# A change to a kernel

A Trainium2 kernel in Tile. Each change is traced through the code before it is run; then its result is given, and at the end why.

## The inputs

From the reference program:

~~~python
D_MODEL = 1024
BATCH = 1
SEQ = 512
DEPTH = 2
GRID_W = 64
CTX_LEN = 256
N_MOD = 9
D_FF = ((8 * D_MODEL // 3 + 127) // 128) * 128
EPS = 1e-6
N_GROUPS = 4
GROUP_W = D_MODEL // N_GROUPS
MIX_W = N_GROUPS * GROUP_W
CONV_K = 31
LN_EPS = 1e-5
LRU_BLOCKS = 4
LRU_CONV_K = 4
LRU_C = 8.0
RWKV_HEAD = 64
RWKV_HEADS = GROUP_W // RWKV_HEAD
DECAY_LORA = 64
AAA_LORA = 64
GATE_LORA = 128
GN_EPS = 64e-5
QK_NOPE = 64
QK_ROPE = 32
V_HEAD = 64
MLA_HEADS = GROUP_W // V_HEAD
Q_LORA = 256
KV_LORA = 128
ROPE_BASE = 10000.0
Q_BLOCK = 128
SM_SCALE = (QK_NOPE + QK_ROPE) ** -0.5
A_COLS = 2 * GROUP_W
B_COLS = 2 * GROUP_W
C_COLS = 3 * GROUP_W + DECAY_LORA + AAA_LORA + GATE_LORA
D_COLS = Q_LORA + KV_LORA + QK_ROPE
IN_COLS = A_COLS + B_COLS + C_COLS + D_COLS
IN_SPLITS = (A_COLS, A_COLS + B_COLS, A_COLS + B_COLS + C_COLS)
RWKV_SPLITS = (GROUP_W, 2 * GROUP_W, 3 * GROUP_W, 3 * GROUP_W + DECAY_LORA,
               3 * GROUP_W + DECAY_LORA + AAA_LORA)
~~~

The reference program's inputs, by name, type and shape:

~~~text
x: float32 [1, 512, 1024]
c: float32 [1, 1024]
ctx: float32 [1, 256, 1024]
c_ctx: float32 [1024]
ada_w: float32 [2, 1024, 9216]
ada_b: float32 [2, 9216]
ffn1_w13: float32 [2, 1024, 5632]
ffn1_w2: float32 [2, 2816, 1024]
ffn2_w13: float32 [2, 1024, 5632]
ffn2_w2: float32 [2, 2816, 1024]
w_in: float32 [2, 1024, 2464]
w_out: float32 [2, 1024, 1024]
cv_dw_w: float32 [2, 31, 256]
cv_dw_b: float32 [2, 256]
cv_ln_g: float32 [2, 256]
cv_ln_b: float32 [2, 256]
lru_conv_w: float32 [2, 4, 256]
lru_conv_b: float32 [2, 256]
lru_wa: float32 [2, 2, 4, 64, 64]
lru_ba: float32 [2, 2, 256]
lru_wx: float32 [2, 2, 4, 64, 64]
lru_bx: float32 [2, 2, 256]
lru_lambda: float32 [2, 2, 256]
rwkv_mu_prev: float32 [2, 1024]
rwkv_mu_next: float32 [2, 1024]
rwkv_w0: float32 [2, 2, 256]
rwkv_w_up: float32 [2, 2, 64, 256]
rwkv_a0: float32 [2, 2, 256]
rwkv_a_up: float32 [2, 2, 64, 256]
rwkv_g_up: float32 [2, 128, 256]
rwkv_k_k: float32 [2, 256]
rwkv_k_a: float32 [2, 256]
rwkv_r_k: float32 [2, 4, 64]
rwkv_gn_g: float32 [2, 256]
rwkv_gn_b: float32 [2, 256]
mla_q_norm: float32 [2, 256]
mla_w_uq: float32 [2, 256, 384]
mla_kv_norm: float32 [2, 128]
mla_w_ukv: float32 [2, 128, 512]
final_norm: float32 [1024]
~~~

## The kernel

This version passes the check below. Parts that the changes do not touch are left out, as marked.

~~~python
import math
from contextlib import ExitStack, contextmanager, nullcontext
from itertools import chain
import concourse.bass as bass
import concourse.tile as tile
from concourse import mybir
from concourse._compat import with_exitstack
F32 = mybir.dt.float32
F32R = mybir.dt.float32r
AF = mybir.ActivationFunctionType
ALU = mybir.AluOpType
PSUM = bass.MemoryType.PSUM
D = 1024
NX = 512
NC = 256
NT = NX + NC
DEPTH = 2
DFF = 2816
EPS = 1e-6
LN_EPS = 1e-5
GN_EPS = 64e-5
SM_SCALE = 96.0 ** -0.5
EH = math.exp(-0.5)
CH = 64
BL = 16
MS = 4 * (BL * 64 + BL)
C_ID = 0
C_MO = 128
C_ML = C_MO + 256
C_I16 = C_ML + 128
C_RS = C_I16 + 256
C_RP = C_RS + 256
C_N = C_RP + 512
PROWS = [
# ... lines 35 to 40 left out
NPR = sum(n for _, n in PROWS)
ARGS = ["cst", "cc", "prm", "x", "ctx", "ada_w", "ffn1_w13", "ffn1_w2", "ffn2_w13", "ffn2_w2", "w_in", "w_rope", "w_out",
# ... lines 43 to 70 left out
def arrange(inp):
    import numpy as np
    a = {"cst": shape_constants()}
    L = DEPTH
# ... lines 75 to 102 left out
def fl(t):
    return t.rearrange("p a t -> p (a t)")
def dhalf(t, h):
    return bass.AP(tensor=t.tensor, offset=t.offset + h * MS, ap=[[64, 64], [2 * MS, 4], [1, 64]])
def ddiag(t):
    return bass.AP(tensor=t.tensor, offset=t.offset, ap=[[MS // 4, 32], [64, BL], [1, BL]])
def upto(g, blocks):
    for end in g:
        blocks -= end
        yield
        if not blocks:
            return
def some(g, n):
    for _ in g:
        for _ in range(n - 1):
            next(g, None)
        yield
def merge(*gens):
    end = object()
    while gens:
        gens = [g for g in gens if next(g, end) is not end]
def seg(t, s):
    return t if s is None else t[:, 128:384] if s == 0 else t.rearrange("p (b t) -> p b t", t=128)[:, 0::3, :]
def like(t, s):
    return t.rearrange("p (b t) -> p b t", t=128) if s == 1 else t
class Unit:
    def __init__(self, **k):
        self.__dict__.update(k)
class Stream:
    def __init__(self, name, n, i):
        self.name, self.n, self.i = name, n, i
        self.x = None
        self.segs = [0, 1] if n == NX else [None]
class Net:
    def __init__(self, ctx, tc, ins, out):
        self.tc, self.nc = tc, tc.nc
        self.ins, self.out = ins, out
        self.n = 0
        self.spl = 4
        self.pool_splits = False
        P = lambda name, bufs=1, **k: ctx.enter_context(tc.tile_pool(name=name, bufs=bufs, **k))
        self.cst = P("cst")
# ... lines 145 to 148 left out
        self.dz = [self.drm.tile([8, MS], F32, name=f"dz{i}") for i in range(6)]
        self.ndz = 0
        self.wide = self.alone = False
        self.held = {}
        self.resc = self.hold("resc", "right")
        self.psg = P("psg", 3, space=PSUM)
        self.wb = self.piece = None
        self.psm = P("psm", 1, space=PSUM)
        self.half = 0
        self.psc = P("psc", 1, space=PSUM)
        self.ps2 = P("ps2", 1, space=PSUM)
        self.sx = Stream("x", NX, 0)
        self.sc = Stream("ctx", NC, 1)
    def nm(self, s):
        self.n += 1
        return f"{s}_{self.n}"
    def hold(self, name, side="left"):
        self.held[name] = self.pool(name, side)
        return self.held[name].__enter__()
    def drop(self, *names):
        for name in names:
            self.held.pop(name).__exit__(None, None, None)
    def weights(self, side="left", raw=3, hi=2, lo=2):
        self.deepw = hi == 4
        self.wbufs = {"raw": raw, "whi": hi, "wlo": lo}
        self.wts = self.hold("wts", side)
    def pG(self):
        return self.psg.tile([128, 512], F32, tag="g", name=self.nm("pg"))
    def pM(self, h=None):
        if self.wide:
            return self.pG()
        if h is None:
            h = self.half = 1 - self.half
        return self.psm.tile([128, 512], F32, tag=f"m{h}", name=self.nm("pm"))
    def pC(self):
        return self.psc.tile([128, 512], F32, tag="c", name=self.nm("pc"))
    def p2(self):
        return self.ps2.tile([128, 1024], F32, tag="t", name=self.nm("pt"))
    def pool(self, name, side="left"):
        return self.tc.tile_pool(name=self.nm(name), bufs=1, side=side, reuse_waits="tile")
    def setup(self):
        nc = self.nc
        self.c = self.cst.tile([128, C_N], F32, name="cst")
        self.ident = self.c[:, C_ID:C_ID + 128]
        def ones(name, v, block=False):
            t = self.cst.tile([128, 128], F32, name=name)
            if block:
                nc.vector.memset(t, 0.0)
                nc.vector.memset(t[0:64, 0:64], v)
                nc.vector.memset(t[64:128, 64:128], v)
            else:
                nc.vector.memset(t, v)
            return t
        self.on = ones("on", 1.0)
        self.bo = ones("bo", 1.0, True)
        def cvec(name, v):
            t = self.cst.tile([128, 1], F32, name=name)
            nc.vector.memset(t, v)
            return t
# ... lines 208 to 210 left out
        self.svf = [self.cst.tile([128, 2, 64], F32, name=f"svf{d}") for d in range(2)]
        self.hfin = self.cst.tile([128, 4], F32, name="hfin")
        self.kTc = self.cst.tile([96, 4, NC], F32, name="kTc")
        self.vtc = self.cst.tile([128, 2, 256], F32, name="vtc")
        with self.pool("ld") as ld:
            cv = ld.tile([128, 16], F32, name="cv")
            nc.sync.dma_start(out=cv, in_=self.ins["cc"])
            nc.sync.dma_start(out=self.ident, in_=self.ins["cst"][:, 0:128])
            th = ld.tile([128, 16], F32, name="cth")
            nc.scalar.activation(out=th, in_=cv, func=AF.Tanh, scale=0.5)
            nc.vector.scalar_tensor_tensor(out=cv, in0=th, scalar=1.0, in1=cv, op0=ALU.add, op1=ALU.mult)
            self.cT = self.cst.tile([128, 8, 32], F32, name="cT")
# ... lines 223 to 225 left out
        self.P, self.M = [], []
    def constants(self):
        nc = self.nc
        nc.sync.dma_start(out=self.c[:, 128:], in_=self.ins["cst"][:, 128:])
        with self.pool("ld") as ld:
            zt = ld.tile([128, MS // 16], F32, name="zero")
            nc.gpsimd.memset(zt, 0.0)
            for t in self.dz:
                nc.sync.dma_start(out=bass.AP(tensor=t.tensor, offset=t.offset, ap=[[MS // 16, 128], [1, MS // 16]]), in_=zt)
    def load(self, S):
        S.xx = (self.res if S.i == 0 else self.resc).tile([128, 8, S.n], F32, name=S.name)
        S.x = [S.xx[:, c, :] for c in range(8)]
        src = self.ins[S.name].rearrange("(c p) n -> p c n", p=128)
        for c in range(0, 8, 2):
            self.nc.sync.dma_start(out=S.xx[:, c:c + 2, :], in_=src[:, c:c + 2, :])
    def params(self, l):
        nc = self.nc
        at = self.par.tile([128, NPR + 80], F32, name=f"pr{l}")
        nc.sync.dma_start(out=at, in_=self.ins["prm"][l])
        pt, bt = at, at[:, NPR:]
        off, o = {}, 0
        for name, n in PROWS:
            off[name] = o
            o += n
        pr = {"bt": bt}
        V = nc.vector
        def g(name, i=0, n=1):
            return pt[:, off[name] + i:off[name] + i + n]
        pr["g"] = g
        d = self.par.tile([128, 64], F32, name=f"der{l}")
        q = 0
        def new(n):
            nonlocal q
            q += n
            return d[:, q - n:q]
        for key, name, n in (("hba", "lru_ba", 4), ("hbx", "lru_bx", 4), ("hw0", "rwkv_w0", 4), ("ha0", "rwkv_a0", 4),
                             ("hka", "rwkv_k_a", 2), ("hlg", "cv_ln_g", 2), ("hlb", "cv_ln_b", 2)):
            pr[key] = new(n)
            V.tensor_scalar(out=pr[key], in0=g(name, 0, n), scalar1=0.5, scalar2=None, op0=ALU.mult)
        pr["c0"] = new(8)
        V.tensor_tensor(out=pr["c0"], in0=g("rwkv_mu_prev", 0, 8), in1=g("rwkv_mu_next", 0, 8), op=ALU.add)
        V.tensor_scalar(out=pr["c0"], in0=pr["c0"], scalar1=-1.0, scalar2=1.0, op0=ALU.mult, op1=ALU.add)
        pr["ka1"] = new(2)
        V.tensor_scalar(out=pr["ka1"], in0=pr["hka"], scalar1=-1.0, scalar2=1.0, op0=ALU.mult, op1=ALU.add)
        lam = g("lru_lambda", 0, 4)
        e, m = new(4), new(4)
        pr["s4"], pr["n4"] = new(4), new(4)
        V.tensor_scalar(out=m, in0=lam, scalar1=-1.0, scalar2=0.0, op0=ALU.mult, op1=ALU.max)
        V.scalar_tensor_tensor(out=e, in0=m, scalar=2.0, in1=lam, op0=ALU.mult, op1=ALU.add)
        nc.scalar.activation(out=e, in_=e, func=AF.Exp, scale=-1.0)
        nc.scalar.activation(out=e, in_=e, func=AF.Ln, bias=1.0)
        V.tensor_tensor(out=e, in0=e, in1=m, op=ALU.add)
        V.tensor_scalar(out=pr["s4"], in0=e, scalar1=4.0, scalar2=None, op0=ALU.mult)
        V.tensor_scalar(out=pr["n4"], in0=e, scalar1=-4.0, scalar2=None, op0=ALU.mult)
        dw = self.par.tile([128, 62], F32, name=f"dw{l}")
        V.tensor_scalar(out=dw, in0=g("cv_dw_w", 0, 62), scalar1=0.5, scalar2=None, op0=ALU.mult)
        pr["dw"] = dw
        self.P.append(pr)
    def ada(self, l):
        nc = self.nc
        mod = self.par.tile([128, 72, 2], F32, name=f"mod{l}")
        sc = self.par.tile([128, 40, 2], F32, name=f"msc{l}")
        sh = lambda i: (lambda c, s: mod[:, i * 8 + c, s:s + 1])
        dv = lambda o: (lambda c, s: sc[:, o + c, s:s + 1])
        self.M.append({"sh": [sh(0), sh(3), sh(6)], "sc": [dv(0), dv(8), dv(16)], "g": [dv(24), sh(5), dv(32)]})
        derived = {1: (0, 1.0, 1.0), 4: (8, 1.0, 1.0), 7: (16, 1.0, 1.0), 2: (24, 0.5, 0.0), 8: (32, 0.5, 0.0)}
        for i0, n in ((0, 2), (2, 1), (3, 2), (5, 1), (6, 2), (8, 1)):
            nj = n * 2
            pa = self.aps()
            for k in range(8):
                for h in range(n):
                    w = self.araw()
                    c0 = (i0 + h) * 1024
                    self.piece = nc.sync.dma_start(out=w, in_=self.ins["ada_w"][l, k * 128:(k + 1) * 128, c0:c0 + 1024]).ins
                    with self.tc.high_priority():
                        for j in range(h * 2, h * 2 + 2):
                            nc.tensor.matmul(pa[j * 32:(j + 1) * 32, :], self.cT[:, k, :], w[:, (j % 2) * 512:(j % 2) * 512 + 512],
                                             start=(k == 0), stop=(k == 7))
                    yield False
            if len(self.P) == l:
                self.params(l)
            row = self.araw()[:, 0:512]
            nc.scalar.copy(out=row[0:nj * 32], in_=pa[0:nj * 32])
            pt = self.aps()
            R = nj * 32
            for i in range(4):
                nc.tensor.transpose(pt[:, i * 128:i * 128 + R], row[0:R, i * 128:(i + 1) * 128], self.ident[0:R, 0:R])
            src = pt.rearrange("p (i j s) -> p i j s", i=4, s=32)
            dst = mod[:, i0 * 8:(i0 + n) * 8, :].rearrange("p (j i) s -> p i j s", i=4)
            b = self.P[l]["bt"][:, i0 * 8:(i0 + n) * 8].rearrange("p (j i) -> p i j", i=4)
            for s in range(2):
                nc.vector.tensor_tensor(out=dst[:, :, :, s], in0=src[:, :, 0:nj, s], in1=b, op=ALU.add)
            for i in range(i0, i0 + n):
                if i in derived:
                    o, a, c = derived[i]
                    nc.vector.tensor_scalar(out=sc[:, o:o + 8, :], in0=mod[:, i * 8:i * 8 + 8, :], scalar1=a, scalar2=c, op0=ALU.mult, op1=ALU.add)
            yield True
    def colsum(self, ones, tiles, N, ps=None):
        ps = self.pM() if ps is None else ps
        for i, t in enumerate(tiles):
            self.nc.tensor.matmul(ps[:, 0:N], ones, t[:, 0:N], start=(i == 0), stop=(i == len(tiles) - 1))
        return ps
    def root(self, r, sums, n, eps):
        if eps is None:
            self.nc.vector.tensor_scalar(out=r, in0=sums, scalar1=1e-24, scalar2=None, op0=ALU.max)
            self.nc.scalar.activation(out=r, in_=r, func=AF.Sqrt)
        else:
            self.nc.scalar.activation(out=r, in_=sums, func=AF.Sqrt, scale=1.0 / n, bias=eps)
        self.nc.vector.reciprocal(out=r, in_=r)
    def rstd(self, tiles, N, groups, n, eps, tag="r", h=None):
# ... lines 336 to 339 left out
        sums = ps[:, 0:nb * G]
# ... lines 341 to 343 left out
        r = self.small.tile([128, 8], F32, tag=tag, name=self.nm("r"), bufs=2)[:, 0:nb * G]
# ... lines 345 to 350 left out
    def meansq(self, pool, S, s, bank=None):
        nc, N = self.nc, NC
        T = lambda tag, bufs=1: pool.tile([128, N], F32, tag=tag, name=self.nm(tag), bufs=bufs)
        sqs, accs = [], [T("nacc", 3) for _ in range(2)]
# ... lines 355 to 366 left out
    def norm(self, pool, hs, l, i, S, bank=None):
        nc = self.nc
        M, st = self.M[l], S.i
        for s in S.segs:
            rs = self.meansq(pool, S, s, bank)
            for c in range(8):
                t = like(pool.tile([128, NC], F32, tag="nt", name=self.nm("nt"), bufs=2), s)
                hi, lo = [seg(hs[c][:, q, :], s) for q in range(2)]
                nc.vector.scalar_tensor_tensor(out=t, in0=seg(S.x[c], s), scalar=M["sc"][i](c, st), in1=like(rs, s), op0=ALU.mult, op1=ALU.mult)
                nc.scalar.activation(out=hi, in_=t, func=AF.Identity, bias=M["sh"][i](c, st))
                nc.vector.scalar_tensor_tensor(out=lo, in0=t, scalar=M["sh"][i](c, st), in1=hi.bitcast(F32), op0=ALU.add, op1=ALU.subtract)
            yield
    def htiles(self, pool, S):
        return [pool.tile([128, 2, S.n], F32R, tag="h", name=self.nm("h"), bufs=8) for _ in range(8)]
    def loadw(self, src, new=None):
        _, nk, ncol = src.shape
        raw = (new or self.wtile)("raw", F32)
        self.nc.sync.dma_start(out=raw[:, 0:nk * ncol].rearrange("p (k c) -> p k c", k=nk), in_=src)
        return self.splitw(raw, nk, ncol, new)
    def wtile(self, tag, dt):
        return self.wts.tile([128, 1024], dt, tag=tag, name=self.nm(tag), bufs=self.wbufs[tag])
    def rawtile(self):
        return self.wtile("raw", F32)
    def splitw(self, raw, nk, ncol, new=None):
        nc = self.nc
        hi, lo = [(new or self.wtile)(t, F32R) for t in ("whi", "wlo")]
        n = nk * ncol
        nc.scalar.copy(out=hi[:, 0:n], in_=raw[:, 0:n])
        self.spl += 1
        eng = nc.gpsimd if self.spl % 3 == 0 or self.pool_splits else nc.vector
        with self.tc.high_priority():
            eng.tensor_tensor(out=lo[:, 0:n], in0=raw[:, 0:n], in1=hi[:, 0:n].bitcast(F32), op=ALU.subtract)
        return hi[:, 0:n].rearrange("p (k c) -> p k c", k=nk), lo[:, 0:n].rearrange("p (k c) -> p k c", k=nk)
    def gemm(self, W, c0, m, hs, N, ps=None, s=None, first=True, last=True):
        ps = self.pG() if ps is None else ps
        nk = len(hs)
        todo = [(0, k, q) for k in range(nk) for q in range(2)] + [(1, k, 0) for k in range(nk)]
        for i, (w, k, q) in enumerate(todo):
            self.nc.tensor.matmul(seg(ps[0:m, 0:N], s), W[w][:, k, c0:c0 + m], seg(hs[k][:, q, 0:N], s), start=(first and i == 0), stop=(last and i == len(todo) - 1))
        return ps
    def gemms(self, Ws, hs, S):
        out = [self.pG() if i < 2 else self.pM() for i in range(len(Ws))]
        for s in S.segs:
            for W, ps in zip(Ws, out):
                self.gemm(W, 0, 128, hs, S.n, ps, s)
        return out
    def split(self, dst, src, N):
        nc = self.nc
        nc.scalar.copy(out=dst[:, 0, 0:N], in_=src[:, 0:N])
        nc.vector.tensor_tensor(out=dst[:, 1, 0:N], in0=src[:, 0:N], in1=dst[:, 0, 0:N].bitcast(F32), op=ALU.subtract)
    def addx(self, S, m, ps, gate, s=None):
        x = seg(S.x[m], s)
        with self.tc.high_priority():
            self.nc.vector.scalar_tensor_tensor(out=x, in0=seg(ps[:, 0:S.n], s), scalar=gate(m, S.i), in1=x, op0=ALU.mult, op1=ALU.add)
    @contextmanager
    def hidden(self, S, side="left"):
        with self.pool("fh", side) as hp, self.pool("fw", side) as fp:
            yield Unit(hp=hp, fp=fp, hs=self.htiles(hp, S))
    def ffn(self, *a):
        for _ in self.ffn_groups(*a):
            pass
    def ffn_groups(self, l, w13, w2, i, S, f, between=None, after=iter(())):
        nc, N = self.nc, S.n
        w13, w2 = self.ins[w13][l], self.ins[w2][l]
        j0, ready = 0, []
        for nj in (4, 4, 4, 4, 4, 2) if S.i else (2, 2, 4, 4, 4, 4, 2) if l == 0 and i == 0 else (2, 4, 4, 4, 4, 4):
            hid = []
            for j in range(j0, j0 + nj):
                with self.tc.issue_after(self.piece) if l == 0 and i == 0 and S.i == 0 and j in (1, 2) else nullcontext():
                    Ws = [self.loadw(w13[o + i]) for i in range(j, j + (2 if j == 0 and self.deepw else 1)) for o in (0, DFF // 128)] if not ready else []
                ready = ready or (self.gemms(Ws, f.hs, S) if j == 0 else [self.gemm(W, 0, 128, f.hs, N) for W in Ws])
                pg, pu = ready.pop(0), ready.pop(0)
                with self.tc.high_priority():
                    t = f.fp.tile([128, N], F32, tag="ft", name=self.nm("ft"), bufs=2)
                    nc.scalar.activation(out=t, in_=pg[:, 0:N], func=AF.Tanh, scale=0.5)
                    nc.vector.scalar_tensor_tensor(out=t, in0=t, scalar=1.0, in1=pg[:, 0:N], op0=ALU.add, op1=ALU.mult)
                    nc.vector.scalar_tensor_tensor(out=t, in0=pu[:, 0:N], scalar=0.5, in1=t, op0=ALU.mult, op1=ALU.mult)
                    hd = f.fp.tile([128, 2, N], F32R, tag="hid", name=self.nm("hid"), bufs=4)
                    self.split(hd, t, N)
                hid.append(hd)
                if between is not None:
                    next(between, None)
            gate = self.M[l]["g"][i]
            for s in S.segs if j0 + nj == DFF // 128 else [None]:
                for mb in range(4):
                    W = self.loadw(w2[mb][:, j0:j0 + nj, :])
                    for m in range(2):
                        self.addx(S, mb * 2 + m, self.gemm(W, m * 128, 128, hid, N, None, s), gate, s)
                if j0 + nj == DFF // 128:
                    next(after, None)
            j0 += nj
            yield
    def frame(self, S, a):
        N = S.n
        cp = self.hold("mc", a)
        self.rkv = [cp.tile([128, 2, N], F32, name=self.nm("rkv")) for _ in range(4)]
        self.wa = cp.tile([128, N], F32, name=self.nm("wa"))
        self.sg = cp.tile([128, N], F32, name=self.nm("sg"))
        ap = self.hold("abd", a)
        self.z = [ap.tile([128, N + 30], F32, name=self.nm("z")) for _ in range(2)]
        self.xv = [ap.tile([128, N], F32, name=self.nm("xv")) for _ in range(2)]
        self.gb = [ap.tile([128, N], F32, name=self.nm("gb")) for _ in range(2)]
        self.cq = [ap.tile([128, N], F32, name=self.nm("cq")) for _ in range(2)]
        self.ckv = ap.tile([128, N], F32, name=self.nm("ckv"))
        self.kr = ap.tile([32, N], F32, name=self.nm("kr"))
        self.ac = [ap.tile([128, N], F32, name=self.nm("ac")) for _ in range(2)]
    def mix(self, l, S, out, f=None, hs=None):
        pr = self.P[l]
        N = S.n
        wide = f is not None
        a, b = ("left", "right") if wide else ("right", "left")
        if hs is None:
            self.frame(S, a)
        if wide:
            with self.pool("wk", a) as wp:
                self.winproj_c(l, S, f.hs, wp, out, pr)
                self.winproj(l, S, f.hs, wp, out, pr)
            self.taps(S, pr)
            self.drop("wts", "fh", "resc")
            with self.pool("rw", b) as wp:
                self.wb = self.pG()
                rw = self.rwkv(l, S, wp, out, pr, 4)
                self.wide = self.alone = True
                ro = self.rwkv_out(l, S, wp, pr, rw)
                with ExitStack() as keep:
                    self.others(l, S, out, pr, a, keep, ro)
                    self.drop("abd")
                    self.wide = False
                    f.hs = self.htiles(self.hold("fh", a), S)
                    f.wn = self.hold("wn", a)
                    for _ in ro:
                        pass
                self.alone, self.wb = False, None
            return
        side = a if S.i else b
        if hs is None:
            hs = self.htiles(self.hold("wh", side), S)
            with self.pool("wn", side) as wp:
                for _ in self.norm(wp, hs, l, 1, S, self.pM):
                    pass
        with self.pool("wk", side) as wp:
            self.winproj_c(l, S, hs, wp, out, pr)
            self.winproj(l, S, hs, wp, out, pr)
        self.drop("wh")
        if out:
            self.taps(S, pr)
        with ExitStack() as keep:
            self.others(l, S, out, pr, a, keep)
        self.drop("abd")
        with self.pool("rw", a) as wp:
            rw = self.rwkv(l, S, wp, out, pr, 3 if S.i else 4)
            if out:
                for _ in self.rwkv_out(l, S, wp, pr, rw):
                    pass
        self.drop("mc")
    def others(self, l, S, out, pr, side, keep, first=iter(())):
        if self.wide:
            ap, bank = self.hold("aw", side), self.pG()
            self.araw = lambda: ap.tile([128, 1024], F32, tag="aw", name=self.nm("aw"), bufs=3)
            self.aps = lambda: bank
            for _ in self.rest:
                pass
        with self.pool("yo", side) as yp:
            with ExitStack() as pools:
                mp = pools.enter_context(self.pool("mla", side))
                m = self.mla(l, S, mp, yp, out, pr)
                if self.wide:
                    for _ in m:
                        pass
                    m = iter(())
                    pools.pop_all().close()
                with self.pool("lru", side) as wp:
                    r = self.lru(l, S, wp, out, pr)
                    if self.wide:
                        merge(chain(m, r))
                    else:
                        merge(m, r)
            if not out:
                return
            op = keep.enter_context(self.pool("ow", "left" if side == "right" else "right"))
            bufs = {"raw": 2, "whi": 3, "wlo": 3} if self.wide else {"raw": 3, "whi": 5, "wlo": 5}
            self.ow = lambda tag, dt: op.tile([128, 512], dt, tag=tag, name=self.nm(tag), bufs=bufs[tag])
            self.conv(l, S, pr)
            with self.pool("y2", side) as yp:
                parts = [(3, self.my)]
                for grp, ts in ((1, self.gb), (0, self.ac)):
                    ys = []
                    for t in ts:
                        yt = self.ysplit(S, yp, 4)
                        self.split(yt, t, S.n)
                        ys.append(yt)
                    parts.append((grp, ys))
                wide, self.wide = self.wide, False
                next(first, None)
                self.wide = wide
                self.wout(l, parts, S)
        if "aw" in self.held:
            self.drop("aw")
    def ysplit(self, S, pool, bufs):
        return pool.tile([128, 2, S.n], F32R, tag="ys", name=self.nm("ys"), bufs=bufs)
    def wout(self, l, parts, S, s=None):
        w, end = self.ins["w_out"][l], len(parts) - 1
        for mb in range(4):
            Ws = [self.loadw(w[grp][mb], self.ow) for grp, _ in parts]
            ps = [self.pG(), self.pG()] if self.alone else self.p2().rearrange("p (i n) -> p i n", i=2)
            for i in range(2):
                o = ps[i] if self.alone else ps[:, i, :]
                for n, (W, (_, ys)) in enumerate(zip(Ws, parts)):
                    self.gemm(W, i * 128, 128, ys, S.n, o, s, n == 0, n == end)
                self.addx(S, mb * 2 + i, o, self.M[l]["g"][1], s)
    def projector(self, l, S, hs, wp, nw=5, nr=2):
        w_in = self.ins["w_in"][l]
        return (lambda c0: self.gemm(self.loadw(w_in[c0 // 128]), 0, 128, hs, S.n),
                lambda name: wp.tile([128, S.n + 3], F32, tag="ww", name=self.nm(name), bufs=nw),
                lambda name: wp.tile([128, S.n], F32, tag="wr", name=self.nm(name), bufs=nr))
    def winproj_c(self, l, S, hs, wp, out, pr):
        nc, V, N = self.nc, self.nc.vector, S.n
        g = pr["g"]
        self.pool_splits = S.i == 0
        proj, W_, R_ = self.projector(l, S, hs, wp)
        w_in = self.ins["w_in"][l]
        first = self.gemms([self.loadw(w_in[8 + c]) for c in range(4 if self.deepw else 2)], hs, S) if len(S.segs) > 1 else []
        for c in range(8):
            if not out and c in (0, 1, 7):
                continue
            ps = first.pop(0) if first else proj(1024 + c * 128)
            up = W_("up")
            V.memset(up[:, 0:1], 0.0)
            V.memset(up[:, N + 1:N + 2], 0.0)
            nc.scalar.copy(out=up[:, 1:N + 1], in_=ps[:, 0:N])
            sh = W_("sh")
            nc.scalar.activation(out=sh[:, 0:N], in_=ps[:, 0:N], func=AF.Identity, scale=pr["c0"][:, c:c + 1])
            V.scalar_tensor_tensor(out=sh[:, 0:N], in0=up[:, 0:N], scalar=g("rwkv_mu_prev", c), in1=sh[:, 0:N], op0=ALU.mult, op1=ALU.add)
            dst = self.rkv[c // 2][:, c % 2, :] if c < 6 else (self.wa if c == 6 else self.sg)
            V.scalar_tensor_tensor(out=dst, in0=up[:, 2:N + 2], scalar=g("rwkv_mu_next", c), in1=sh[:, 0:N], op0=ALU.mult, op1=ALU.add)
            if c == 6:
                nc.scalar.activation(out=dst[0:64], in_=dst[0:64], func=AF.Tanh)
            if c == 7:
                nc.scalar.activation(out=dst, in_=dst, func=AF.Tanh, scale=0.5)
                V.tensor_scalar(out=dst, in0=dst, scalar1=0.5, scalar2=0.5, op0=ALU.mult, op1=ALU.add)
        k, kk = self.rkv[1], self.rkv[3]
        for p in range(2):
            V.tensor_scalar(out=kk[:, p, :], in0=k[:, p, :], scalar1=g("rwkv_k_k", p), scalar2=None, op0=ALU.mult)
            sq = R_("ksq")
            nc.scalar.activation(out=sq, in_=kk[:, p, :], func=AF.Square)
            self.root(sq, self.colsum(self.bo, [sq], N)[:, 0:N], 1, None)
            V.tensor_tensor(out=kk[:, p, :], in0=kk[:, p, :], in1=sq, op=ALU.mult)
        self.pool_splits = False
    def winproj(self, l, S, hs, wp, out, pr, nw=5, nr=2):
        nc, V, N = self.nc, self.nc.vector, S.n
# ... lines 617 to 680 left out
    def rotcols(self, w):
        nc = self.nc
        for o in (0, 16):
            nc.vector.tensor_scalar(out=w[:, :, 32 + o:40 + o], in0=w[:, :, o + 8:o + 16], scalar1=-1.0, scalar2=None, op0=ALU.mult)
            nc.vector.tensor_copy(out=w[:, :, 40 + o:48 + o], in_=w[:, :, o:o + 8])
    def taps(self, S, pr):
        V, N = self.nc.vector, S.n
        for j in range(31):
            for c in range(2):
                z, ac = self.z[c][:, j:j + N], self.ac[c]
                w = pr["dw"][:, j * 2 + c:j * 2 + c + 1]
                if j == 0:
                    V.tensor_scalar(out=ac, in0=z, scalar1=w, scalar2=pr["g"]("cv_dw_b", c), op0=ALU.mult, op1=ALU.add)
                else:
                    V.scalar_tensor_tensor(out=ac, in0=z, scalar=w, in1=ac, op0=ALU.mult, op1=ALU.add)
    def conv(self, l, S, pr):
        nc, V, N = self.nc, self.nc.vector, S.n
        ds, sqs = self.ac, []
        ps = self.colsum(self.on, ds, N)
        for c, ac in enumerate(ds):
# ... lines 701 to 711 left out
    def lru(self, l, S, wp, out, pr):
        nc, V, N = self.nc, self.nc.vector, S.n
        W = wp.tile([128, 8, 128], F32, name=self.nm("lw"))
        nc.sync.dma_start(out=W, in_=self.ins["lru_w"][l])
        T = lambda tag: wp.tile([128, N], F32, tag=tag, name=self.nm(tag), bufs=2)
# ... lines 717 to 746 left out
    def mla(self, l, S, wp, yp, out, pr):
        nc, V, N = self.nc, self.nc.vector, S.n
# ... lines 749 to 752 left out
        wkv = wp.tile([128, 4, 2, 64], F32, name=self.nm("wkv"))
        nc.sync.dma_start(out=wkv, in_=self.ins["ukv_w"][l])
        if out:
            wuq = wp.tile([128, 8, 128], F32, name=self.nm("wuq"))
            nc.sync.dma_start(out=wuq[:, :, 0:96], in_=self.ins["uq_w"][l].rearrange("p k h c -> p (k h) c"))
            self.rotcols(wuq[:, :, 64:128])
        vt = wp.tile([128, 4, 256], F32, name=self.nm("vt")) if isx else self.vtc
# ... lines 760 to 766 left out
        for h0 in (0, 2):
            kTs, qTs = [], []
            for h in (h0, h0 + 1):
                kT = wp.tile([96, N], F32, tag="kT", name=self.nm("kT"), bufs=2) if isx else self.kTc[:, h, :]
# ... lines 771 to 778 left out
                qT = wp.tile([96, N], F32, tag="qT", name=self.nm("qT"), bufs=2)
# ... lines 780 to 782 left out
                if isx:
                    nc.scalar.copy(out=qT[0:64], in_=ps[0:64, 0:N])
                    t1 = wp.tile([128, nk * 128], F32, tag="p", name=self.nm("r1"), bufs=2)[:, 0:N]
# ... lines 786 to 795 left out
            for qb in range(nb):
                pts = []
                for h, kT, qT in zip((h0, h0 + 1), kTs, qTs):
                    pt = wp.tile([128, nk, 128], F32, tag="pt", name=self.nm("pt"), bufs=2)
# ... lines 800 to 804 left out
                    st = wp.tile([128, 4], F32, tag="st", name=self.nm("st"), bufs=4)
                    p = wp.tile([128, n], F32, tag="p", name=self.nm("p"), bufs=2)
# ... lines 807 to 828 left out
    def rwkv(self, l, S, wp, out, pr, deep):
        nc, V, ins, N = self.nc, self.nc.vector, self.ins, S.n
        g = pr["g"]
        r, k, v, kk = self.rkv
        wau = wp.tile([128, 2, 2, 256], F32, name=self.nm("wau"))
        nc.sync.dma_start(out=wau, in_=ins["up_w"][l])
        yt = bs = None
        if out:
            yt, bs = [wp.tile([128, 2, N], F32, name=self.nm(t)) for t in ("yt", "bs")]
        nch = N // CH
        self.nu, self.nch, self.lta = deep, nch, [None, None]
        self.batch = S.i == 0 and self.wb is None
        us, seen = [], set()
        for b0 in range(0, nch, 2):
            for d in range(2):
                b = b0 if d == 0 else nch - 2 - b0
                us.append(Unit(i=len(us), S=S, wp=wp, pr=pr, wau=wau, bs=bs, yt=yt, out=out, d=d, b=b, fresh=b not in seen,
                               first=b0 == 0, last=b0 == nch - 2))
                seen.add(b)
        stages = [(self.rw_elem,)] + ([(self.rw_sub, self.rw_lev)] if deep == 3 else [(self.rw_sub,), (self.rw_lev,)]) + [(self.rw_chain,)]
        n, m = len(us), len(stages)
        for i in range(n + m - 1):
            merge(*[self.urgent(chain(*[f(us[i - j]) for f in stages[j]]), j) for j in range(m - 1, -1, -1) if 0 <= i - j < n])
        return yt, bs
    def urgent(self, g, j):
        while True:
            with self.tc.high_priority(100 * j):
                try:
                    next(g)
                except StopIteration:
                    return
            yield
    def rwkv_out(self, l, S, wp, pr, rw):
        nc, V, ins, N = self.nc, self.nc.vector, self.ins, S.n
        g = pr["g"]
        v = self.rkv[2]
        yt, bs = rw
        n = NC
        full = {"raw": ["lq0", "lq1"], "whi": ["bk0", "bk1"], "wlo": ["lq2", "bk2"]} if self.nu == 3 else \
            {"raw": ["lq0", "lq1", "lq2"], "whi": ["bk0", "bk1", "lq3"], "wlo": ["bk2", "wr2", "bk3"]}
        gup = wp.tile([128, 256], F32, name=self.nm("gup"))
        nc.sync.dma_start(out=gup, in_=ins["g_up"][l])
        yo = [wp.tile([128, 2, N], F32R, tag=f"wr{p}", name=self.nm("ys"), bufs=1) for p in range(2)]
        for s in S.segs:
            ring = {"raw": ["lq0"], "whi": ["lq1", "bk0"], "wlo": ["bk1"]} if s == 0 else full
            def ow(tag, dt):
                ring[tag].append(ring[tag].pop(0))
                return wp.tile([128, 512], dt, tag=ring[tag][-1], name=self.nm(tag), bufs=1)
            of = lambda t: like(t[:, 0:n if s is not None else N], s)
            def sums(w, t):
                ps = self.pM(s)
                nc.tensor.matmul(of(ps), w, t, start=True, stop=True)
                return of(ps)
            for p in range(2):
                y, b = seg(yt[:, p, :], s), seg(bs[:, p, :], s)
                sq = wp.tile([128, n if s is not None else N], F32, tag="e3" if s is not None or N == n else f"wr{self.nu - 1}", name=self.nm("gsq"), bufs=1)
                V.scalar_tensor_tensor(out=y, in0=sums(self.bo, y), scalar=-1.0 / 64, in1=y, op0=ALU.mult, op1=ALU.add)
                nc.scalar.activation(out=of(sq), in_=y, func=AF.Square)
                rs = self.rstd([sq], n if s is not None else N, 2, 64, self.vgn, "rg%s" % s, s)
                V.scalar_tensor_tensor(out=y, in0=y, scalar=g("rwkv_gn_g", p), in1=of(rs), op0=ALU.mult, op1=ALU.mult)
                V.tensor_tensor(out=b, in0=sums(self.bo, b), in1=seg(v[:, p, :], s), op=ALU.mult)
                V.scalar_tensor_tensor(out=y, in0=y, scalar=g("rwkv_gn_b", p), in1=b, op0=ALU.add, op1=ALU.add)
                V.tensor_tensor(out=y, in0=y, in1=sums(gup[:, p * 128:(p + 1) * 128], seg(self.sg, s)), op=ALU.mult)
                hi, lo = [seg(yo[p][:, q, :], s) for q in range(2)]
                nc.scalar.copy(out=hi, in_=y)
                V.tensor_tensor(out=lo, in0=y, in1=hi.bitcast(F32), op=ALU.subtract)
            yield
            if not self.alone:
                self.ow = ow
            self.wout(l, [(2, yo)], S, s)
    def slot(self, u, shape, tag, bufs):
        return u.wp.tile(shape, F32, tag=f"{tag}{u.i % bufs}", name=self.nm(tag), bufs=1)
    def rw_elem(self, u):
# ... lines 902 to 904 left out
        r, k, v, kk = self.rkv
        N = 2 * CH
        S = slice(b * CH, b * CH + N)
        T = lambda tag: wp.tile([128, 2, N], F32, tag=tag, name=self.nm(tag), bufs=2 if self.wb is not None and tag in ("lw", "ta") else 1)
        U = lambda tag, bufs: self.slot(u, [128, 4, 128], tag, bufs)
# ... lines 910 to 928 left out
        cs, e3 = T("cs"), T("e3")
# ... lines 930 to 943 left out
        u.pc = wp.tile([128, 4], F32, tag="pc", name=self.nm("pc"), bufs=self.nu)
# ... lines 945 to 950 left out
        for h in range(2):
            R = slice(h * 64, h * 64 + 64)
# ... lines 953 to 964 left out
        for p in range(2):
# ... lines 966 to 970 left out
            Q = slice(p * 2, p * 2 + 2)
            H = [slice(h * 64, h * 64 + 64) for h in range(2)]
            for rows in (0, 1):
                for h in range(2):
                    R = H[h if rows == 0 else 1 - h]
                    V.tensor_tensor(out=lq[R, Q] if rows == 0 else wr[R, Q, 0:ny, H[h]], in0=pv[R, :, 0:ny, H[h]],
                                    in1=mo[R, 0:ny].unsqueeze(1).to_broadcast([64, 2, ny, 64]), op=ALU.mult)
                if rows == 0 and p == 1:
                    u.d1 = self.drm.tile([8, MS], F32, tag="lt", name=self.nm("dl"), bufs=3)
# ... lines 980 to 1001 left out
    def gates(self, u, half):
        nc, d, pr, n = self.nc, u.d, u.pr, 4 * CH
        t = self.lta[d] = u.wp.tile([128, 2, 2, n], F32, tag=f"lta{d}", name=self.nm("lta"), bufs=1)
        for q, bias in enumerate(("hw0", "ha0")):
            ps = self.pM(0)
            for p in range(2):
                nc.tensor.matmul(ps[:, p * n:(p + 1) * n], u.wau[:, d, q, p * 128:(p + 1) * 128], self.wa[:, half * n:(half + 1) * n], start=True, stop=True)
            for p in range(2):
                nc.scalar.activation(out=t[:, q, p, :], in_=ps[:, p * n:(p + 1) * n], func=AF.Tanh, scale=0.5, bias=pr[bias][:, d * 2 + p:d * 2 + p + 1])
    def rw_sub(self, u):
        nc, V = self.nc, self.nc.vector
        wp, d = u.wp, u.d
        z = wp.tile([32, BL, BL], F32, tag="bz", name=self.nm("bz"), bufs=1)
        t = wp.tile([32, 64], F32, tag="bt", name=self.nm("bt"), bufs=1)
        nc.gpsimd.tensor_tensor(out=z, in0=self.c[0:32, C_I16:C_I16 + 256].rearrange("p (i j) -> p i j", i=BL), in1=u.u, op=ALU.subtract)
        for k in (range(BL - 2, 0, -1) if d == 0 else range(1, BL - 1)):
            I, J = (slice(0, k), slice(k + 1, BL)) if d == 0 else (slice(k + 1, BL), slice(0, k))
# ... lines 1019 to 1026 left out
        zt = wp.tile([32, BL, BL], F32, tag="zt", name=self.nm("zt"), bufs=1)
# ... lines 1028 to 1035 left out
    def rw_lev(self, u):
# ... lines 1037 to 1045 left out
        for h in range(2):
            R = slice((1 - h) * 64, (1 - h) * 64 + 64)
# ... lines 1048 to 1050 left out
        x, e = u.x, wp.tile([128, 4, 64], F32, tag="ee", name=self.nm("ee"), bufs=1)
        L = u.lq[:, :, 0, :]
        QH = [(q, slice(h * 64, h * 64 + 64)) for q in range(4) for h in range(2)]
        def each(f):
            ps = self.pM(1)[:, 0:256].rearrange("p (q t) -> p q t", q=4)
            for q, H in QH:
                f(ps[H, q, :], q, H)
            return ps
# ... lines 1059 to 1065 left out
        A, B = (slice(0, 32), slice(32, 64)) if d == 0 else (slice(32, 64), slice(0, 32))
        PA, PB = [[slice(h * 64 + t.start, h * 64 + t.stop) for h in range(2)] for t in (A, B)]
        for I, O, a, b, s, t in ((PA, PB, L, x, B, A), (PB, PA, e, xt, A, B)):
# ... lines 1069 to 1078 left out
    def rw_chain(self, u):
# ... lines 1080 to 1082 left out
        HS = [slice(h * 64, h * 64 + 64) for h in range(2)]
# ... lines 1084 to 1090 left out
        for c in order:
# ... lines 1092 to 1097 left out
            w = wp.tile([128, 128], F32, tag="w", name=self.nm("w"), bufs=1)
# ... lines 1099 to 1109 left out
            PH = [(p, H) for p in range(2) for H in HS]
# ... lines 1111 to 1127 left out
    def finish(self, pool, f):
        nc, S = self.nc, self.sx
        bt = self.P[0]["bt"]
        for s in S.segs:
            rs = self.meansq(f.fp, S, s)
            for c in range(8):
                t = like(pool.tile([128, NC], F32, tag="fo", name=self.nm("fo"), bufs=8), s)
                nc.vector.scalar_tensor_tensor(out=t, in0=seg(S.x[c], s), scalar=bt[:, 72 + c:73 + c], in1=like(rs, s), op0=ALU.mult, op1=ALU.mult)
                nc.sync.dma_start(out=seg(self.out[c * 128:(c + 1) * 128, :], s), in_=t)
            yield
    def run(self):
        sx, sc = self.sx, self.sc
        done = lambda g: [None for _ in g]
        self.setup()
        with self.hidden(sx) as f:
            self.weights("left", 4, 3, 3)
            with self.pool("aw", "right") as ap:
                self.araw = lambda: ap.tile([128, 1024], F32, tag="aw", name=self.nm("aw"), bufs=8)
                self.aps = self.pM
                a0 = self.ada(0)
                for i in range(8):
                    next(a0)
                self.load(sx)
                next(x for x in a0 if x)
                done(self.norm(f.fp, f.hs, 0, 0, sx))
                todo = some(upto(a0, 1), 5)
                def feed():
                    while True:
                        next(todo, None)
                        yield
                hx = Unit()
                def after():
                    yield from self.norm(f.fp, hx.hs, 0, 1, sx)
                ff = self.ffn_groups(0, "ffn1_w13", "ffn1_w2", 0, sx, f, feed(), after())
                next(ff)
                done(todo)
                with self.tc.issue_after(self.piece):
                    self.load(sc)
                def early():
                    yield from some(upto(a0, 2), 2)
                    with self.tc.issue_after(self.piece):
                        self.params(1)
                with self.hidden(sc) as fc:
                    todo = early()
                    done(self.norm(fc.fp, fc.hs, 0, 0, sc))
                    self.ffn(0, "ffn1_w13", "ffn1_w2", 0, sc, fc, feed())
                done(todo)
                with self.tc.issue_after(self.piece):
                    self.constants()
            self.drop("wts")
            self.weights()
            self.araw, self.aps = self.rawtile, self.pG
            a1 = self.ada(1)
            late = todo = some(chain(a0, upto(a1, 2)), 4)
            next(ff)
            self.mix(0, sc, True)
            self.frame(sx, "right")
            hx.hs = self.htiles(self.hold("wh", "right"), sx)
            done(chain(ff, late))
            self.drop("wts")
        self.weights()
        with self.hidden(sc) as f:
            late = upto(a1, 1)
            ff = chain(self.norm(f.fp, f.hs, 0, 2, sc), self.ffn_groups(0, "ffn2_w13", "ffn2_w2", 2, sc, f, late))
            self.mix(0, sx, True, None, hx.hs)
            hp = self.hold("fh", "right")
            fx = Unit(hs=self.htiles(hp, sx))
            with self.pool("wn", "right") as wp:
                done(self.norm(wp, fx.hs, 0, 2, sx, self.pM))
            done(chain(ff, late))
            f.hs = self.htiles(f.hp, sc)
            done(self.norm(f.fp, f.hs, 1, 0, sc))
            self.ffn(1, "ffn1_w13", "ffn1_w2", 0, sc, f)
        f = fx
        with self.pool("fw") as f.fp:
            hs = self.htiles(hp, sx)
            ff = self.ffn_groups(0, "ffn2_w13", "ffn2_w2", 2, sx, f, some(upto(a1, 1), 2), self.norm(f.fp, hs, 1, 0, sx))
            next(ff)
            self.mix(1, sc, False)
            done(ff)
        self.drop("wts")
        self.weights("right", 4, 4, 4)
        with self.pool("fw") as f.fp:
            f.hs, hs = hs, self.htiles(hp, sx)
            self.ffn(1, "ffn1_w13", "ffn1_w2", 0, sx, f, None, self.norm(f.fp, hs, 1, 1, sx))
        f.hs, self.rest = hs, a1
        self.mix(1, sx, True, f)
        done(self.norm(f.wn, f.hs, 1, 2, sx, self.p2))
        self.weights("left", 4, 4, 4)
        with self.pool("fw") as f.fp, self.pool("fin") as fin:
            self.ffn(1, "ffn2_w13", "ffn2_w2", 2, sx, f, None, self.finish(fin, f))
        self.drop("wts", "wn", "fh", "mc")
@with_exitstack
def net_kernel(ctx, tc, *args):
    Net(ctx, tc, dict(zip(ARGS, args[:-1])), args[-1]).run()
def kernel(**inputs):
# ... lines 1224 to 1230 left out
    for name, a in arrange(inputs).items():
        arrays[f"in_{name}_dram"] = a
        args.append(nc.dram_tensor(f"in_{name}_dram", a.shape, _mybir.dt.from_np(a.dtype), kind="ExternalInput").ap())
    args.append(nc.dram_tensor("out_0_dram", (D, NX), F32, kind="ExternalOutput").ap())
# ... lines 1235 to 1239 left out
~~~

## The check

Each version is built for the chip and then run in the instruction-level simulator with its race detector on. The run must end, and the outputs must be finite and agree with the reference within bounds. A version can fail by a data race, a semaphore race, a deadlock, NaN or inf, wrong values, a read of memory that it has not written, or a refusal by the build. The simulator fills memory that was never written with NaN and refuses most reads of bytes that still belong to an earlier tile. Tile gives a tile its slot at its first write; tiles of one tag take their slots in the order in which the code first writes them, while other ready work may be reordered; a deadlock over slots is found when the kernel is built.

## Change 1, to the kernel above

~~~diff
--- before.py
+++ after.py
@@ -149,6 +149,7 @@
         self.dz = [self.drm.tile([8, MS], F32, name=f"dz{i}") for i in range(6)]
         self.ndz = 0
         self.wide = self.alone = False
+        self.aacc = None
         self.held = {}
         self.resc = self.hold("resc", "right")
         self.psg = P("psg", 3, space=PSUM)
@@ -168,6 +169,8 @@
     def drop(self, *names):
         for name in names:
             self.held.pop(name).__exit__(None, None, None)
+    def sums(self, pool):
+        self.aacc = lambda s: pool.tile([128, 512], F32, tag=f"aa{s}", name=self.nm("aa"))
     def weights(self, side="left", raw=3, hi=2, lo=2):
         self.deepw = hi == 4
         self.wbufs = {"raw": raw, "whi": hi, "wlo": lo}
@@ -290,6 +293,16 @@
         self.M.append({"sh": [sh(0), sh(3), sh(6)], "sc": [dv(0), dv(8), dv(16)], "g": [dv(24), sh(5), dv(32)]})
         derived = {1: (0, 1.0, 1.0), 4: (8, 1.0, 1.0), 7: (16, 1.0, 1.0), 2: (24, 0.5, 0.0), 8: (32, 0.5, 0.0)}
         for i0, n in ((0, 2), (2, 1), (3, 2), (5, 1), (6, 2), (8, 1)):
+            if self.aacc:
+                if len(self.P) == l:
+                    self.params(l)
+                for i in range(i0, i0 + n):
+                    yield from self.ada_sums(l, i, mod)
+                    if i in derived:
+                        o, a, c = derived[i]
+                        nc.vector.tensor_scalar(out=sc[:, o:o + 8, :], in0=mod[:, i * 8:i * 8 + 8, :], scalar1=a, scalar2=c, op0=ALU.mult, op1=ALU.add)
+                yield True
+                continue
             nj = n * 2
             pa = self.aps()
             for k in range(8):
@@ -320,6 +333,34 @@
                     o, a, c = derived[i]
                     nc.vector.tensor_scalar(out=sc[:, o:o + 8, :], in0=mod[:, i * 8:i * 8 + 8, :], scalar1=a, scalar2=c, op0=ALU.mult, op1=ALU.add)
             yield True
+    def ada_sums(self, l, i, mod):
+        nc = self.nc
+        both = l == 0 or i < 5
+        engs = (nc.vector, nc.gpsimd)[0:1 + both]
+        for h in range(2):
+            acc = [self.aacc(s) for s in range(len(engs))]
+            c0 = i * 1024 + h * 512
+            for kk in range(4):
+                w = self.araw().rearrange("p (k c) -> p k c", k=2)
+                self.piece = nc.sync.dma_start(out=w, in_=self.ins["ada_w"][l, kk * 256:(kk + 1) * 256, c0:c0 + 512].rearrange("(k p) c -> p k c", p=128)).ins
+                for k in range(2):
+                    for s, eng in enumerate(engs):
+                        cs = self.cT[:, kk * 2 + k, s:s + 1]
+                        if kk + k == 0:
+                            eng.tensor_scalar(out=acc[s], in0=w[:, k], scalar1=cs, scalar2=None, op0=ALU.mult)
+                        else:
+                            eng.scalar_tensor_tensor(out=acc[s], in0=w[:, k], scalar=cs, in1=acc[s], op0=ALU.mult, op1=ALU.add)
+                yield False
+            pt = self.aps()[:, 0:8].rearrange("p (j s) -> p j s", s=2)
+            todo = [(j, s) for s in range(len(engs)) for j in range(4)]
+            with self.tc.high_priority():
+                for j, s in todo:
+                    nc.tensor.matmul(pt[:, j, s:s + 1], acc[s][:, j * 128:(j + 1) * 128], self.on[:, 0:1], start=(j + s == 0), stop=((j, s) == todo[-1]))
+                f = slice(i * 8 + h * 4, i * 8 + h * 4 + 4)
+                n = len(engs)
+                nc.vector.tensor_tensor(out=mod[:, f, 0:n], in0=pt[:, :, 0:n], in1=self.P[l]["bt"][:, f].unsqueeze(2).to_broadcast([128, 4, n]), op=ALU.add)
+        if not both:
+            nc.vector.memset(mod[:, i * 8:i * 8 + 8, 1], 0.0)
     def colsum(self, ones, tiles, N, ps=None):
         ps = self.pM() if ps is None else ps
         for i, t in enumerate(tiles):
@@ -520,12 +561,6 @@
                     pass
         self.drop("mc")
     def others(self, l, S, out, pr, side, keep, first=iter(())):
-        if self.wide:
-            ap, bank = self.hold("aw", side), self.pG()
-            self.araw = lambda: ap.tile([128, 1024], F32, tag="aw", name=self.nm("aw"), bufs=3)
-            self.aps = lambda: bank
-            for _ in self.rest:
-                pass
         with self.pool("yo", side) as yp:
             with ExitStack() as pools:
                 mp = pools.enter_context(self.pool("mla", side))
@@ -560,8 +595,6 @@
                 next(first, None)
                 self.wide = wide
                 self.wout(l, parts, S)
-        if "aw" in self.held:
-            self.drop("aw")
     def ysplit(self, S, pool, bufs):
         return pool.tile([128, 2, S.n], F32R, tag="ys", name=self.nm("ys"), bufs=bufs)
     def wout(self, l, parts, S, s=None):
@@ -1201,6 +1234,7 @@
         f = fx
         with self.pool("fw") as f.fp:
             hs = self.htiles(hp, sx)
+            self.sums(f.fp)
             ff = self.ffn_groups(0, "ffn2_w13", "ffn2_w2", 2, sx, f, some(upto(a1, 1), 2), self.norm(f.fp, hs, 1, 0, sx))
             next(ff)
             self.mix(1, sc, False)
@@ -1209,8 +1243,12 @@
         self.weights("right", 4, 4, 4)
         with self.pool("fw") as f.fp:
             f.hs, hs = hs, self.htiles(hp, sx)
-            self.ffn(1, "ffn1_w13", "ffn1_w2", 0, sx, f, None, self.norm(f.fp, hs, 1, 1, sx))
-        f.hs, self.rest = hs, a1
+            with self.pool("aw") as ap:
+                self.araw = lambda: ap.tile([128, 1024], F32, tag="aw", name=self.nm("aw"), bufs=2)
+                self.sums(ap)
+                self.ffn(1, "ffn1_w13", "ffn1_w2", 0, sx, f, some(a1, 2), self.norm(f.fp, hs, 1, 1, sx))
+                done(a1)
+        f.hs = hs
         self.mix(1, sx, True, f)
         done(self.norm(f.wn, f.hs, 1, 2, sx, self.p2))
         self.weights("left", 4, 4, 4)
~~~

### Trace

1. Hunks in order.
 - `__init__` sets `self.aacc = None`.
 - `sums` stores a maker of `[128, 512]` F32 tiles with tag `aa{s}` (2 KiB, one slot).
 - `ada` gets a branch taken when `self.aacc` is set.
 - `ada_sums` is new: DVE/Pool multiply-accumulate, `[128,1]` matmuls into an `aps` bank, and a write to `mod`.
 - `others` loses the `aw` pool, the held bank and the loop over `self.rest`; the later drop of `aw` goes too.
 - `run` calls `self.sums(f.fp)` before layer 0's last FFN. Around layer 1's first FFN it adds an `aw` pool with two raw slots, and drives `some(a1, 2)` there, then `done(a1)`.
 - The partly hidden `__init__`, `setup`, `winproj`, `mla`, `meansq` and `rw_*` bodies are not touched by the diff.

2. Which groups take the new branch? `a1` has groups (0,2),(2,1),(3,2),(5,1),(6,2),(8,1).
 - `upto(a1, 2)` takes the first two and `late = upto(a1, 1)` takes (3,2), finished by `done(chain(ff, late))`. All of that precedes `self.sums(f.fp)`.
 - `a1` is then paused at `yield True` of (3,2). Its next resume tests `self.aacc` for (5,1) and finds it set.
 - So only i = 5, 6, 7, 8 with l = 1 arrive. `both = l == 0 or i < 5` is False and `engs` is `(nc.vector,)`. The GpSimd form is never emitted, so its legality does not arise.

3. Step counts. Per i the branch yields two halves times four `kk`, 8 False, then one True per group.
 - (5,1) gives 9, as before. `some(..., 2)` needs 5 calls of `between`, and ff has 22 j values: enough.
 - (6,2) and (8,1) give 17 + 9 = 26, so 13 calls of the 22 in layer 1's first FFN. `done(a1)` finds nothing left.

4. Arithmetic of one half, i = 5, h = 0.
 - `c0 = 5120`. For kk = 0 the DMA fills `w[p, k, c]` with row `k*128 + p`; the first op, `kk + k == 0`, writes `acc` as a product. At kk = 1, k = 0, rows 256.. meet `cT[:, 2, 0:1]`; the last, kk = 3, k = 1, has rows 896.. and `cT[:, 7]`.
 - The old matmul paired rows `k*128` with `cT[:, k, :]`, and column s of 32 was the stream, so the pairing agrees.
 - The matmul with `self.on[:, 0:1]` gives out[m] = sum over p of acc[p, j*128+m]. The destination is `mod[:, 40 + j, 0]`, with bias `bt[:, 40 + j]`. The old mapping sent channel block j of the first half to the same column. For h = 1, f is 44..47 and c0 is 5632. Values agree up to rounding.

5. PSUM bits: can `start=(j + s == 0)` on one matmul of four spoil the others?
 - The Trainium skill's PSUM page says `first_mm` clears the bits of the whole bank in the written quadrants, and a later matmul without it overwrites where a bit is clear. j = 0 writes column 0; j = 1, 2, 3 write columns 2, 4, 6, whose bits are clear, so they overwrite.
 - The bank is one `[128, 512]` tile of 2 KiB, so no other live group shares it. The four go to one in-order engine on one bank of one tile, and the same page says PSUM writes land in issue order.
 - The read is `pt[:, :, 0:1]`, columns 0, 2, 4, 6 only. Unwritten odd columns are not read.

6. Is `mod[..., 1]` written before its readers? For i = 7 and 8 the derived `tensor_scalar` reads both columns. `nc.vector.memset(mod[:, i * 8:i * 8 + 8, 1], 0.0)` runs after the halves and before that op, on the same tile, so the dependency is tracked. Column 1 for i ≥ 5 in layer 1 would matter only to the context stream's gate and second FFN. `mix(1, sc, False)` returns from `others` before `wout`, and no layer 1 `ffn2` is run on `sc`. The zero is unused.

7. Are the sources written? `self.P[1]` comes from `early()`'s `self.params(1)`, so `len(self.P) == l` is false and `bt` exists. `self.on` comes from `setup`. Gate i = 5 is complete by `done(ff)`, ahead of the wide mix. i = 6, 7 are complete before `norm(..., 1, 2, ...)` and i = 8 before its FFN.

8. Slot cycles.
 - `aa0` has one slot: the half h = 1 first writes it after the four matmuls of h = 0 have read it, and those precede it in the code.
 - `next(ff)` calls `between` twice, 4 steps, stopping after kk = 3; `acc` then stays live across `mix(1, sc, False)`, which never asks for tag `aa0`. Its raw tiles have already been consumed by DVE ops, so the `raw` ring of 3 is not held.
 - `self.aps` is still `pG`: the bank is taken, written and read without a yield between, so no bank waits on later code. In layer 1's FFN the `ready` pair for j = 1 sits in `m0`, `m1`, not in the `g` ring, and is popped before any third call. No circle.
 - The two `aw` slots are each freed by their own accumulations.

9. Pool order. `aw` opens left inside `fw` and closes before it; `wts` there is on the right. The FFN keeps creating `f.fp` tiles while `aw` is open, as the `fw`/`fin` pair also does. After closure `self.aacc` and `self.araw` point at a closed pool, but `a1` is exhausted, so nobody calls them.

10. Space.
 - The second region adds 2×4 + 2 = 10 KiB while no mix pools are open: weights 48, the `h` ring 32, residuals 24, `fw` near 26, constants and parameters about 20, far under 208.
 - The first adds 2 KiB during `mix(1, sc, False)`. The matching `mix(0, sc, True)` has the same FFN pools, and its `rw` pool also holds `yt` and `bs`, 4 KiB, plus `gup`, absent here. The growth is covered for that phase; earlier mix phases hold smaller pools as printed, though hidden tiles keep this from a full total.

11. The removed block. It held one `g` bank and an `aw` pool during `others`. Nothing else reads `self.rest` or that bank, and the drop was removed with the hold. The `abd`, `yo`, `ow` nesting is otherwise unchanged, with one more free bank.

12. Operands. The DVE `scalar_tensor_tensor` has two SBUF tensors starting at partition 0 and a `[128,1]` pointer; in-place `acc` is elementwise. `tensor_tensor` has just one PSUM input. Matmul operands are F32 throughout, output 1 column. All legal as the engine pages state.

13. No fault was found. The riskiest access is the shared bank with a single start flag, closed by `start=(j + s == 0)` on a fresh tile and the read limited to `0:n`. What remains is the hidden builder rules and space. The forecast is a pass.

Verdict before the run: it passes the check (chance of passing: 88 in 100).

### Result

The version passed the check. It also gave the right result on a Trainium2 chip.

## Why change 1 passed

A near version was refused by the build:

~~~text
ValueError: I-492: Engine Pool is invalid for TensorScalarPtr instruction. Must be DVE. A scalar_tensor_tensor runs only on the Vector engine (DVE), and the compiler refuses the program. Use nc.vector.scalar_tensor_tensor
  line 116, in some: for _ in g:
  line 110, in upto: for end in g:
  line 300, in ada: yield from self.ada_sums(l, i, mod)
  line 352, in ada_sums: eng.scalar_tensor_tensor(out=acc[s], in0=w[:, k], scalar=cs, in1=acc[s], op0=ALU.mult, op1=ALU.add)
~~~

From that version to this one:

~~~diff
--- before.py
+++ after.py
@@ -511,7 +511,5 @@
         self.ckv = ap.tile([128, N], F32, name=self.nm("ckv"))
         self.kr = ap.tile([32, N], F32, name=self.nm("kr"))
-    def accs(self, S, side):
-        p = self.hold("acp", side)
-        self.ac = [p.tile([128, S.n], F32, name=self.nm("ac")) for _ in range(2)]
+        self.ac = [ap.tile([128, N], F32, name=self.nm("ac")) for _ in range(2)]
     def mix(self, l, S, out, f=None, hs=None):
         pr = self.P[l]
@@ -525,5 +523,4 @@
                 self.winproj_c(l, S, f.hs, wp, out, pr)
                 self.winproj(l, S, f.hs, wp, out, pr)
-            self.accs(S, a)
             self.taps(S, pr)
             self.drop("wts", "fh", "resc")
@@ -535,5 +532,5 @@
                 with ExitStack() as keep:
                     self.others(l, S, out, pr, a, keep, ro)
-                    self.drop("acp", "abd")
+                    self.drop("abd")
                     self.wide = False
                     f.hs = self.htiles(self.hold("fh", a), S)
@@ -554,9 +551,8 @@
         self.drop("wh")
         if out:
-            self.accs(S, a)
             self.taps(S, pr)
         with ExitStack() as keep:
             self.others(l, S, out, pr, a, keep)
-        self.drop(*["acp"] * out, "abd")
+        self.drop("abd")
         with self.pool("rw", a) as wp:
             rw = self.rwkv(l, S, wp, out, pr, 3 if S.i else 4)
@@ -1180,5 +1176,5 @@
             self.weights("left", 4, 3, 3)
             with self.pool("aw", "right") as ap:
-                self.araw = lambda: ap.tile([128, 1024], F32, tag="aw", name=self.nm("aw"), bufs=7)
+                self.araw = lambda: ap.tile([128, 1024], F32, tag="aw", name=self.nm("aw"), bufs=8)
                 self.aps = self.pM
                 a0 = self.ada(0)
@@ -1187,5 +1183,4 @@
                 self.load(sx)
                 next(x for x in a0 if x)
-                self.sums(ap)
                 done(self.norm(f.fp, f.hs, 0, 0, sx))
                 todo = some(upto(a0, 1), 5)
@@ -1216,5 +1211,4 @@
             self.weights()
             self.araw, self.aps = self.rawtile, self.pG
-            self.sums(self.wts)
             a1 = self.ada(1)
             late = todo = some(chain(a0, upto(a1, 2)), 4)
@@ -1226,5 +1220,4 @@
             self.drop("wts")
         self.weights()
-        self.aacc = None
         with self.hidden(sc) as f:
             late = upto(a1, 1)
~~~

The easiest place to break was the engine list in `ada_sums`: `engs = (nc.vector, nc.gpsimd)[0:1 + both]`, with `both = l == 0 or i < 5`. Whenever `both` is true, the second engine reaches `eng.scalar_tensor_tensor(out=acc[s], in0=w[:, k], scalar=cs, ...)` on Pool, and the message states the rule: a `scalar_tensor_tensor` runs only on the Vector engine.

What keeps this version right is where `self.aacc` becomes set. `if self.aacc:` stays false until `self.sums(f.fp)` ahead of layer 0's second x FFN. By then `a0` is exhausted and `late = upto(a1, 1)` has finished group (3,2), so only i = 5 to 8 of layer 1 enter the branch. There `both` is False and `engs` holds `nc.vector` alone; the Pool call is never emitted.

The near version called `self.sums(ap)` right after `next(x for x in a0 if x)`, so `a0`'s next group entered the branch with l = 0 and `both` true. The message's stack runs through `some`, `upto`, `ada` and `ada_sums`, which fits `todo = some(upto(a0, 1), 5)`. This version lacks that call, and also `self.sums(self.wts)` before `a1`, which would have brought in l = 1 groups with i < 5.

The trace in hindsight. The forecast was right, by the right cause. Step 2 decided it: only i = 5 to 8 of layer 1 take the branch, so "The GpSimd form is never emitted".
Step 1 is false on one point: its last item says the diff does not touch the `__init__` body, but the first hunk adds `self.aacc = None` there, as the first item of the same step says. This does not affect the forecast.
Step 10 is right that "no mix pools are open": `self.drop("mc")` closes the earlier one and the next `frame` follows only in the wide mix. Its "the `h` ring 32" is right too: `f.hs` and `hs` both use tag `h` with `bufs=8` in `hp`, and 8 × 2 × 512 × 4 bytes is 32 KiB.
Step 10's total rests on hidden tiles; the build settles that space suffices and that the slots of step 8 do not deadlock.

To carry over. When a helper picks its engines from a condition, list the loop indices that reach it at each enabling point, and check that no reachable case issues `scalar_tensor_tensor` on Pool.
